# A change to a kernel

A Trainium2 kernel in Tile for eight cores. Each change is traced through the code before it is run; then its result is given, and at the end why.

## The inputs

From the reference program:

~~~python
D_MODEL = 1024
BATCH = 1
SEQ = 256
DEPTH = 1
DEC_BATCH = 1
DEC_SEQ = 2048
PAST_LEN = 256
GRID_W = 64
CONV_DIM = 512
CONV_WIDTH = 31
N_HEADS = 8
QK_NOPE = 64
QK_ROPE = 32
V_DIM = 64
Q_LORA = 256
KV_LORA = 128
N_EXPERTS = 16
EXPERT_FF = 512
EC_FACTOR = 2
ROPE_BASE = 10000.0
Q_BLOCK = 128
EPS = 1e-6
IN_SIZES = (2 * CONV_DIM, Q_LORA, KV_LORA, QK_ROPE, 2 * D_MODEL)
IN_COLS = sum(IN_SIZES)
IN_SPLITS = tuple(int(s) for s in np.cumsum(IN_SIZES)[:-1])
kernel_name = 'hybrid_conformer_mla_ec_moe_diffusion_step'
~~~

The reference program's inputs, by name, type and shape, before any split over the cores:

~~~text
x_prompt: bfloat16 [1, 256, 1024]
x_sample: bfloat16 [1, 2048, 1024]
cache_ckv: bfloat16 [1, 1, 256, 128]
cache_kpe: bfloat16 [1, 1, 256, 32]
c: bfloat16 [1, 1024]
c_ctx: bfloat16 [1024]
w_ada: bfloat16 [1, 1024, 6144]
b_ada: bfloat16 [1, 6144]
norm1: bfloat16 [1, 1024]
w_in: bfloat16 [1, 1024, 3488]
conv_dw: bfloat16 [1, 31, 512]
conv_dw_b: bfloat16 [1, 512]
conv_ln_g: bfloat16 [1, 512]
conv_ln_b: bfloat16 [1, 512]
w_conv_out: bfloat16 [1, 512, 1024]
q_norm: bfloat16 [1, 256]
w_qb: bfloat16 [1, 256, 768]
kv_norm: bfloat16 [1, 128]
w_kvb: bfloat16 [1, 128, 1024]
w_o_mla: bfloat16 [1, 512, 1024]
w_out: bfloat16 [1, 1024, 1024]
norm2: bfloat16 [1, 1024]
w_router: bfloat16 [1, 1024, 16]
w_e_gate: bfloat16 [1, 16, 1024, 512]
w_e_up: bfloat16 [1, 16, 1024, 512]
w_e_down: bfloat16 [1, 16, 512, 1024]
final_norm: bfloat16 [1024]
~~~

## The kernel

This version passes the check below. Parts that the changes do not touch are left out, as marked.

~~~python
import numpy as np
import ml_dtypes
import concourse.bass as bass
from concourse.libnrt import PhysicalAddress
from concourse.replica_groups import get_dma_mask_from_physical, logical_to_physical_core_id
from concourse import mybir
F32 = mybir.dt.float32
F32R = mybir.dt.float32r
F16 = mybir.dt.float16
BF16 = mybir.dt.bfloat16
I32 = mybir.dt.int32
U32 = mybir.dt.uint32
AF = mybir.ActivationFunctionType
OP = mybir.AluOpType
AX = mybir.AxisListType
ALL = ("core_a", "core_b", "hbm")
GROUPS = [list(range(8))]
EPS = 1e-6
def input_shard_spec():
    return {
        "w_ada": (None, None, ALL),
        "b_ada": (None, ALL),
        "w_qb": (None, None, ALL),
        "w_kvb": (None, None, ALL),
        "w_e_gate": (None, ALL, None, None),
        "w_e_up": (None, ALL, None, None),
        "w_e_down": (None, ALL, None, None),
    }
def _tables():
    n, half = 2048, 16
    rows = n // 64
    r = np.repeat(np.arange(rows), 64).astype(np.float32)
    c = np.tile(np.arange(64), rows).astype(np.float32)
    fr = (10000.0 ** (-np.arange(0, half, 2, dtype=np.float32) / half)).astype(np.float32)
    ar, ac = r[:, None] * fr, c[:, None] * fr
    cos = np.concatenate([np.cos(ar), np.cos(ar), np.cos(ac), np.cos(ac)], 1).astype(np.float32)
    sin = np.concatenate([-np.sin(ar), np.sin(ar), -np.sin(ac), np.sin(ac)], 1).astype(np.float32)
    tok = np.concatenate([cos, sin], 1)
    return tok, np.ascontiguousarray(tok.T)
def kernel(tc, ins, outs, dbg=None):
    nc = tc.nc
    P = 128
# ... lines 43 to 66 left out
    NR = 4
# ... lines 68 to 71 left out
    caps = np.tile(np.array([256.0, 32.0], np.float32), (128, 1))
# ... lines 73 to 87 left out
    with es:
        const = es.enter_context(tc.tile_pool(name="const", bufs=1))
        dram = es.enter_context(tc.tile_pool(name="dram", bufs=1, space=bass.MemoryType.DRAM))
        ps = es.enter_context(tc.tile_pool(name="ps", bufs=4, space=bass.MemoryType.PSUM))
        wk = es.enter_context(tc.tile_pool(name="wk", bufs=2))
        arena = es.enter_context(tc.tile_pool(name="arena", bufs=1))
        def A(shape, dt, off, name):
            return arena.tile(shape, dt, name=name, offset=off)
        R2, R3, R4, R5, R6, R7, R8, R9, R10 = 55808, 88064, 103936, 112128, 122304, 135456, 144672, 149792, 157984
        def mmt(shape=None, dt=F32):
            return ps.tile(shape or [P, 512], dt, tag="mm", bufs=4, name="mmt")
        def dump(name, ap, eng=None):
            if dbg is not None and name in dbg:
                (eng or nc.sync).dma_start(dbg[name], ap)
        V, S, G, T = nc.vector, nc.scalar, nc.gpsimd, nc.tensor
        id32 = const.tile([P, P], F32, name="id32")
        id16 = const.tile([P, P], F16, name="id16")
        idbf = const.tile([P, P], BF16, name="idbf")
        vrows = const.tile([64, P], BF16, name="vrows")
# ... lines 107 to 114 left out
        nc.sync.dma_start(vrows[8:16, :], ins["c_ctx"][:].rearrange("(k p) -> k p", p=P))
        nc.scalar.dma_start(idbf[:], c_idbf[:, :])
        nc.sync.dma_start(vrows[16:24, :], ins["norm1"][0, :].rearrange("(k p) -> k p", p=P))
        nc.scalar.dma_start(vrows[24:30, :], ins["b_ada"][0, :].rearrange("(k p) -> k p", p=P))
# ... lines 119 to 122 left out
        dwr = const.tile([31, 512], BF16, name="dwr")
# ... lines 124 to 134 left out
        nc.sync.dma_start(id32[:], c_id32[:, :])
        nc.sync.dma_start(id16[:], c_id16[:, :])
        nc.sync.dma_start(winA[:, :, 1024:1440], wisrc[:, :, 1024:1440])
        qkg = const.tile([P, 384], BF16, name="qkg")
        nc.sync.dma_start(qkg[:, 0:256], ins["q_norm"][0:1, :].broadcast_to([P, 256]))
        nc.sync.dma_start(qkg[:, 256:384], ins["kv_norm"][0:1, :].broadcast_to([P, 128]))
        rtok = const.tile([P, 3, 64], F32, name="rtok")
# ... lines 142 to 144 left out
        mask = const.tile([P, 2], F32, name="mask")
        nc.sync.dma_start(mask[:], c_msk[bass.ds(pid, 1), :, :].rearrange("o p t -> (o p) t"))
        wkv = const.tile([P, 128], BF16, name="wkv")
        nc.sync.dma_start(wkv[:], ins["w_kvb"][0])
        wqr = const.tile([P, 2, 96], BF16, name="wqr")
        nc.sync.dma_start(wqr[:], ins["w_qb"][0].rearrange("(k p) c -> p k c", p=P))
        cck = const.tile([P, 2, 128], BF16, name="cck")
        nc.sync.dma_start(cck[:], ins["cache_ckv"][0, 0].rearrange("(a p) f -> p a f", p=P))
        ckp = const.tile([P, 2, 32], BF16, name="ckp")
# ... lines 154 to 157 left out
        nc.sync.dma_start(rfeat[64:128, :], c_feat[:, :])
        wco = A([P, 4, 1024], BF16, R4, "wco")
        for q4 in range(4):
            c0 = 1440 + q4 * 512
# ... lines 162 to 164 left out
        partS = dram.tile([2048, 1024], BF16, name="partS")
        partP = dram.tile([256, 1024], BF16, name="partP")
        zt = const.tile([P, 512], BF16, name="zt")
# ... lines 168 to 170 left out
        onesh = const.tile([P, P], F16, name="onesh")
        V.memset(onesh[:], 1.0 / 512)
        onesb = const.tile([P, P], BF16, name="onesb")
        V.memset(onesb[:], 1.0 / 512)
        epst = const.tile([P, 1], F32, name="epst")
        V.memset(epst[:], EPS)
        negh = const.tile([P, 4], F32, name="negh")
        V.memset(negh[:], -0.5)
        pv = mmt([P, 512], BF16)
        T.transpose(pv[:, 0:64], vrows[:], idbf[0:64, 0:64])
        vc = const.tile([P, 64], F32, name="vc")
        V.tensor_copy(vc[:], pv[:, 0:64])
        sg = wk.tile([P, 16], F32, name="sg")
        S.activation(sg[:], vc[:, 0:16], AF.Tanh, scale=0.5)
        sl = wk.tile([P, 16], F32, name="sl")
        V.scalar_tensor_tensor(sl[:], sg[:], 1.0, vc[:, 0:16], OP.add, OP.mult)
        V.tensor_scalar(sl[:], sl[:], 0.5, None, OP.mult)
        st = const.tile([P, 8, 4], F16, name="st")
# ... lines 189 to 195 left out
        mtmp = wk.tile([P, 6, 4], F32, name="mtmp")
        V.tensor_copy(mtmp[:].rearrange("p a b -> p (a b)"), pm[:, 0:24])
        mloc = const.tile([P, 6, 2], F32, name="mloc")
        V.tensor_tensor(mloc[:], mtmp[:, :, 0:2], mtmp[:, :, 2:4], OP.add)
        V.tensor_tensor(mloc[:], mloc[:], vc[:, 24:30].unsqueeze(2).to_broadcast([P, 6, 2]), OP.add)
        mall = const.tile([P, 8, 12], F32, name="mall")
        with tc.collective(replica_groups=GROUPS, shared_outs=[mall[:]], sems=1) as cc:
            (recv,) = cc.sems
            inc = cc.remote_dma_broadcast_einops(mall[:], mloc[:].rearrange("p a b -> p (a b)"), remote_sem=recv, repeat="R p f -> S p R f")
            cc.wait_inc(recv, inc, acquire=[mall[:]])
        ss = const.tile([P, 4], F32, name="ss")
        V.memset(ss[:], 1.0)
        rs = const.tile([P, 4], F32, name="rs")
        xT = A([P, 8, 348], F32, R2 + 18432, "xT")
        xs = [None] * 3
        for t in (1, 0, 2):
            n = 128 if t < 2 else 92
            junk = wk.tile([P, 1024], BF16, name="junk", bufs=1)
            S.activation(junk[0:n, :], xt[0:n, t, :], AF.Square, accum_out=ss[0:n, t:t + 1])
        G.tensor_scalar(rs[:], ss[:], 1.0 / 1024, EPS, OP.mult, OP.add)
        G.tensor_tensor(rs[:], rs[:], negh[:], OP.pow)
# ... lines 217 to 220 left out
        for k in range(8):
            px = mmt()
            for t in range(3):
                n = 128 if t < 2 else 92
                T.transpose(px[:, t * 128:t * 128 + n], xs[t][0:n, k * 128:(k + 1) * 128], id32[0:n, 0:n])
            (S.copy if k % 2 else V.tensor_copy)(xT[:, k, :], px[:, 0:348])
        mv = mall[:].rearrange("p r (j w) -> p (r j) w", w=2)
        a1 = const.tile([P, 8, 2], F32, name="a1")
# ... lines 229 to 232 left out
        for k in range(8):
            htmp = wk.tile([P, 288], F32, name="htmp")
            for (a, b, w) in ((0, 62, 1), (62, 348, 0)):
                V.tensor_scalar(hh[:, k, a:b], xT[:, k, a:b], a1[:, k, w:w + 1], sh1[:, k, w:w + 1], OP.mult, OP.add)
            for (a, b, w) in ((30, 62, 1), (62, 318, 0)):
                S.activation(htmp[:, a - 30:b - 30], xT[:, k, a:b], AF.Identity, bias=sh1[:, k, w:w + 1], scale=a1[:, k, w:w + 1])
            G.tensor_tensor(hl[:, k, :], htmp[:], hh[:, k, 30:318], OP.subtract)
        for (a, m) in ((0, 0), (15, 1), (318, 0), (333, 1)):
# ... lines 241 to 243 left out
        TT = ((0, 32), (32, 128), (160, 128))
        kvout = const.tile([32, 160], BF16, name="kvout")
        qs = const.tile([P, 6], F32, name="qs")
        V.memset(qs[:], 1.0)
        qr = const.tile([P, 6], F32, name="qr")
        pqs = [ps.tile([P, 512], F32, tag=tg, bufs=2, name="pq") for tg in ("o", "o", "st")]
        for t, (o, n) in enumerate(TT):
            for k in range(8):
                T.matmul(pqs[t][0:n, 0:416], hh[:, k, 30 + o:30 + o + n], winA[:, k, 1024:1440], start=(k == 0), stop=False)
        qkvs = []
        for t, (o, n) in enumerate(TT):
            pq = pqs[t]
            for k in range(8):
                T.matmul(pq[0:n, 0:416], hl[:, k, o:o + n], winA[:, k, 1024:1440], start=False, stop=(k == 7))
            qkv = A([P, 416], F32, R2 + 6144 + t * 1664, f"qkv{t}")
            V.tensor_copy(qkv[0:n, :], pq[0:n, 0:416])
            junk = wk.tile([P, 1024], BF16, name="junk", bufs=1)
            S.activation(junk[0:n, 0:256], pq[0:n, 0:256], AF.Square, accum_out=qs[0:n, 2 * t:2 * t + 1])
            S.activation(junk[0:n, 256:384], pq[0:n, 256:384], AF.Square, accum_out=qs[0:n, 2 * t + 1:2 * t + 2], scale=float(2 ** 0.5))
            qkvs.append(qkv)
        for t, (o, n) in enumerate(TT):
            c = slice(2 * t, 2 * t + 2)
            G.tensor_scalar(qr[:, c], qs[:, c], 1.0 / 256, EPS, OP.mult, OP.add)
            G.tensor_tensor(qr[:, c], qr[:, c], negh[:, 0:2], OP.pow)
# ... lines 268 to 273 left out
            ksw = wk.tile([P, 32], F32, name="ksw")
# ... lines 275 to 288 left out
            pt3 = pt[:, 0:384].rearrange("p (b c) -> p b c", b=3)[:, :, 0:n]
            S.copy(snd[:, 0:3, o:o + n], pt3)
            S.copy(snd[64:96, 6, o:o + n], pt[0:32, 384:384 + n])
            V.tensor_tensor(snd[:, 3:6, o:o + n], pt3, snd[:, 0:3, o:o + n], OP.subtract)
            V.tensor_tensor(snd[96:128, 6, o:o + n], pt[0:32, 384:384 + n], snd[64:96, 6, o:o + n], OP.subtract)
        gat = A([P, 8, 7, 288], F16, R2, "gat")
        kvd = dram.tile([32, 8, 160], BF16, name="kvd")
# ... lines 296 to 302 left out
        for ch in range(4):
            T.transpose(pdw[:, ch * 32:ch * 32 + 31], dwr[:, ch * 128:(ch + 1) * 128], idbf[0:31, 0:31])
        dwT = const.tile([P, 4, 32], BF16, name="dwT")
        V.tensor_scalar(dwT[:, :, 0:31], pdw[:, 0:128].rearrange("p (a b) -> p a b", a=4)[:, :, 0:31], 0.5, None, OP.mult)
        hgb = const.tile([P, 8], F32, name="hgb")
        V.tensor_scalar(hgb[:], vc[:, 34:42], 0.5, None, OP.mult)
        diags = []
        for ch in range(4):
            dg = A([P, 31, 128], BF16, (R3, R3 + 7936, R7, R3)[ch], f"diag{ch}")
            diags.append(dg)
            G.tensor_tensor(dg[:], idbf[:].unsqueeze(1).to_broadcast([P, 31, 128]), dwT[:, ch, 0:31].unsqueeze(2).to_broadcast([P, 31, 128]), OP.mult)
        vt = A([P, 4, 348], F16, R6, "vt")
        cv = A([P, 4, 288], F32, R6 + 2784, "cv")
        cvh = A([P, 4, 288], F16, R6 + 9696, "cvh")
        for ch in range(4):
            pb = mmt()
            for k in range(8):
                T.matmul(pb[:, 0:348], winA[:, k, 512 + ch * 128:640 + ch * 128], hh[:, k, :], start=(k == 0), stop=(k == 7))
            sgb = wk.tile([P, 348], F32, name="sgb", bufs=1)
            S.activation(sgb[:], pb[:, 0:348], AF.Tanh, scale=0.5)
            pa = mmt()
            for k in range(8):
# ... lines 325 to 327 left out
        def conv_taps():
            for ch in range(4):
                pc = ps.tile([P, 512], F32, tag="o", bufs=2, name="pc")
                for tap in range(31):
                    T.matmul(pc[:, 0:318], diags[ch][:, tap, :], vt[:, ch, tap:tap + 318], start=(tap == 0), stop=(tap == 30))
                    if tap % 4 == 3:
                        yield
                S.activation(cv[:, ch, 0:32], pc[:, 0:32], AF.Identity, bias=vc[:, 30 + ch:31 + ch])
                S.activation(cv[:, ch, 32:288], pc[:, 62:318], AF.Identity, bias=vc[:, 30 + ch:31 + ch])
                V.tensor_copy(cvh[:, ch, :], cv[:, ch, :])
                yield
        cs = A([P, 4, 288], F16, R6 + 9696, "cs")
        def conv_norm():
            pmu = mmt()
            for ch in range(4):
                T.matmul(pmu[:, 0:288], onesh[:], cvh[:, ch, :], start=(ch == 0), stop=(ch == 3))
            sqb = A([P, 4, 288], BF16, R6 + 7392, "sqb")
            V.tensor_tensor(cv[:], cv[:], pmu[:, 0:288].unsqueeze(1).to_broadcast([P, 4, 288]), OP.subtract)
            S.activation(sqb[:], cv[:], AF.Square)
            yield
            yield
            pva = mmt()
            for ch in range(4):
                T.matmul(pva[:, 0:288], onesb[:], sqb[:, ch, :], start=(ch == 0), stop=(ch == 3))
            lr = A([P, 288], F32, R6 + 12000, "lr")
            S.activation(lr[:], pva[:, 0:288], AF.Sqrt, bias=epst[:, 0:1])
            V.reciprocal(lr[:], lr[:])
            V.tensor_tensor(cv[:], cv[:], lr[:].unsqueeze(1).to_broadcast([P, 4, 288]), OP.mult)
# ... lines 356 to 362 left out
        mrow = const.tile([P, 2, 48], F32, name="mrow")
        V.tensor_copy(mrow[:], mv.rearrange("p g w -> p w g"))
        t2 = wk.tile([P, 2, 8], F32, name="t2")
# ... lines 366 to 371 left out
        mr = const.tile([96, P], F32, name="mr")
        V.tensor_copy(mr[:], pr[0:96, 0:128])
        mr16 = const.tile([96, P], F16, name="mr16")
        V.tensor_copy(mr16[:], pr[0:96, 0:128])
        mdram = dram.tile([2, 48, P], F32, name="mdram")
        nc.sync.dma_start(mdram[:].rearrange("w g p -> (w g) p"), mr[:])
        mdram16 = dram.tile([2, 48, P], F16, name="mdram16")
        nc.sync.dma_start(mdram16[:].rearrange("w g p -> (w g) p"), mr16[:])
        wq = const.tile([P, 2, 128], BF16, name="wq")
# ... lines 381 to 383 left out
        KA = A([97, 2560], F32R, 0, "KA")
        QA = A([97, 2304], F32R, 10240, "QA")
        ckT = A([P, 256], BF16, 19456, "ckT")
        ckP = A([P, 2, 8, 32], F16, 19968, "ckP")
        VA = A([P, 20, 128], F16, R8, "VA")
# ... lines 389 to 391 left out
        id32r = const.tile([P, P], F32R, name="id32r")
        V.tensor_copy(id32r[:], id32[:])
        one1 = const.tile([P, 1], F32, name="one1")
        V.memset(one1[:], 1.0)
        pck = mmt([P, 1024], BF16)
        for a in range(2):
            T.transpose(pck[:, a * 128:(a + 1) * 128], cck[:, a, :], idbf[:])
            T.transpose(pck[0:32, 256 + a * 128:384 + a * 128], ckp[:, a, :], idbf[:])
        V.tensor_copy(ckT[:], pck[:, 0:256])
        S.copy(KA[64:96, 0:256], pck[0:32, 256:512])
        pk = mmt()
        T.matmul(pk[0:64, 0:256], wkv[:, 0:64], ckT[:], start=True, stop=True)
        S.copy(KA[0:64, 0:256], pk[0:64, 0:256])
        for h in range(2):
            G.tensor_copy(ckP[:, h, :, :], gat[:, :, 2 + 3 * h, 0:32])
        def cpr(h, a=0, n=256):
            return ckP[:, h, :, :].rearrange("p a b -> p (a b)")[:, a:a + n]
        QS = QA[:, 0:2048].rearrange("p (b r t) -> p r b t", b=4, r=8)
        def build_k(m):
# ... lines 411 to 421 left out
            for h in range(2):
                T.matmul(pk[0:64, 0:n], wkv[:, 0:64], srcs[h], start=(h == 0), stop=(h == 1))
            S.copy(KA[0:64, c0:c0 + n], pk[0:64, 0:n])
            V.tensor_tensor(dpe, pe_[0], pe_[1], OP.add)
        def build_q(m):
# ... lines 427 to 434 left out
            if m < 4:
                for r in range(2):
                    (S.copy if r else V.tensor_copy)(QS[0:64, 2 * m + r, :, :], pq[0:64, r * 256:r * 256 + 256].rearrange("p (b t) -> p b t", b=4))
                qm = wk.tile([P, 512], F32, name="qm", bufs=1)
                V.tensor_tensor(qm[64:128, :], pq[64:128, :], rfeat[64:128, m * 512:m * 512 + 512], OP.mult)
# ... lines 440 to 442 left out
            else:
                S.copy(QA[0:96, 2048:2304], pq[0:96, 0:256])
        def build_v(g):
            pvv = mmt()
            cnt = 8 if g < 2 else 4
            for i in range(cnt):
# ... lines 449 to 451 left out
                elif ch < 18:
                    r, hf = (ch - 2) // 2, (ch - 2) % 2
                    lhs = gat[:, r, 2, 32 + hf * 128:160 + hf * 128]
                else:
                    lhs = cpr(0, (ch - 18) * 128, 128)
                T.matmul(pvv[:, i * 64:(i + 1) * 64], lhs, wkv[:, 64:128], start=True, stop=True)
            V.tensor_copy(VA[:, g * 8:g * 8 + cnt, 0:64], pvv[:, 0:cnt * 64].rearrange("p (a b) -> p a b", a=cnt))
        cg = A([P, 8, 288], F16, R7, "cg")
        ga = A([P, 8, 288], F16, R7 + 4608, "ga")
        def gate(j):
            pg = mmt()
            for k in range(8):
                T.matmul(pg[:, 0:288], winG[:, k, j * 128:128 + j * 128], hh[:, k, 30:318], start=(k == 0), stop=(k == 7))
            S.activation((cg if j < 8 else ga)[:, j % 8, :], pg[:, 0:288], AF.Tanh, scale=0.5)
        def wco_unit(j):
            pg = mmt()
            for k in range(4):
                T.matmul(pg[:, 0:288], wco[:, k, j * 128:(j + 1) * 128], cs[:, k, :], start=(k == 0), stop=(k == 3))
            V.scalar_tensor_tensor(cg[:, j, :], cg[:, j, :], 1.0, pg[:, 0:288], OP.add, OP.mult)
# ... lines 471 to 483 left out
        def gates():
            for j in range(16):
                gate(j)
                yield
        def wcos():
            for j in range(8):
                wco_unit(j)
                yield
        def chain(*gens):
            for g in gens:
                yield from g
        def merge(*streams):
            live = [[g, n, 0] for g, n in streams]
            while live:
                st_ = min(live, key=lambda z: z[2] / z[1])
                try:
                    next(st_[0])
                    st_[2] += 1
                except StopIteration:
                    live.remove(st_)
        def view(t_, a, t):
            o, n = TT[t]
            return t_[:, a * o:a * o + a * n].rearrange("p (a f) -> p a f", a=a)
        def pass1(b):
            tiles = range(16, 18) if b == 4 else range(4 * b, 4 * b + 4)
            keysets = [(2304, 256)] if b == 4 else [(i * 512, 512 if i < 4 else 256) for i in range(5)]
            for z in tiles:
                mx = wk.tile([P, 5], F32, name="mx", bufs=3)
                for i, (k0, n) in enumerate(keysets):
                    p1 = mmt()
                    T.matmul(p1[:, 0:n], QA[0:96, z * 128:z * 128 + 128], KA[0:96, k0:k0 + n], start=True, stop=True)
                    V.tensor_reduce(mx[:, i:i + 1], p1[:, 0:n], AX.X, OP.max)
                    yield
                V.tensor_reduce(Z[:, z, 96:97], mx[:, 0:len(keysets)], AX.X, OP.max, negate=True)
            n = 128 * len(tiles)
            pz = mmt()
            for i, z in enumerate(tiles):
                T.matmul(pz[0:97, i * 128:(i + 1) * 128], Z[:, z, :], id16[:], start=True, stop=True)
            S.copy(QA[96:97, b * 512:b * 512 + n], pz[96:97, 0:n])
            yield
        def pass2(b, odst):
            chunks = range(18, 20) if b == 4 else range(18)
            n = 256 if b == 4 else 512
            po = ps.tile([P, 512], F32, tag="o", bufs=2, name="po")
            pend = []
            def pv(last):
                ch, pe, first = pend.pop(0)
                T.matmul(po[:, 0:n], VA[:, ch, :], pe[:, 0:n], start=first, stop=last)
            for i, ch in enumerate(chunks):
                pS = ps.tile([P, 512], F32, tag="st", bufs=2, name="pS")
                T.matmul(pS[:, 0:n], KA[:, ch * 128:(ch + 1) * 128], QA[:, b * 512:b * 512 + n], start=True, stop=True)
                pe = wk.tile([P, 512], F16, name="pe", bufs=4)
                S.activation(pe[:, 0:n], pS[:, 0:n], AF.Exp)
                pend.append((ch, pe, i == 0))
                if len(pend) > 1:
                    pv(False)
                yield
            pv(True)
            yield
            epi.append(epilogue(b, n, po, odst))
        def epilogue(b, n, po, odst):
            nq = n // 128
            srow = wk.tile([65, 512], F32, name="srow", bufs=1)
            S.copy(srow[64:65, 0:n], po[64:65, 0:n])
            yield
            pr_ = mmt()
            for i in range(nq):
                T.matmul(pr_[:, i:i + 1], srow[64:65, i * 128:(i + 1) * 128], one1[64:65, 0:1], start=True, stop=True)
            rc4 = wk.tile([P, 4], F32, name="rc4")
            V.reciprocal(rc4[:, 0:nq], pr_[:, 0:nq])
            rrep = wk.tile([P, 4, 64], F32R, name="rrep", bufs=1)
# ... lines 555 to 557 left out
            for i in range(nq):
                T.matmul(pb_[0:64, i * 128:(i + 1) * 128], rrep[:, i, :], id32r[:], start=True, stop=True)
            rc = wk.tile([64, 512], F32, name="rc", bufs=1)
            S.copy(rc[:, 0:n], pb_[0:64, 0:n])
            V.tensor_tensor(odst, po[0:64, 0:n].rearrange("p (a b) -> p a b", a=8), rc[:, 0:n].rearrange("p (a b) -> p a b", a=8), OP.mult)
            yield
        def exchange_o(t):
            src, dst = view(osb, 8, t), view(oal, 8, t)
            with tc.collective(replica_groups=GROUPS, shared_outs=[dst], sems=1) as cc:
                (s0,) = cc.sems
                inc = cc.remote_dma_broadcast_einops(dst, src, remote_sem=s0, rearrange="R p S f -> S p R f")
                cc.wait_inc(s0, inc, acquire=[dst])
        def tail(t):
            o, n = TT[t]
            w = 1 if t == 0 else 0
            o8, o4 = view(oal, 8, t), view(oap, 4, t)
# ... lines 574 to 576 left out
            for g in range(2):
# ... lines 578 to 581 left out
                aog = wk.tile([P, 4, 128], F32, name="aog", bufs=1)
# ... lines 583 to 587 left out
            junk = wk.tile([P, 1024], BF16, name="junk", bufs=1)
            for hf in range(2):
                po = mmt()
                for k in range(8):
                    T.matmul(po[0:n, :], mix[:, k, o:o + n], wout[:, k, hf * 512:(hf + 1) * 512], start=(k == 0), stop=(k == 7))
                c = slice(hf * 512, (hf + 1) * 512)
                V.tensor_tensor(x2[0:n, t, c], po[0:n, :], rowv["g1", w][0:n, c], OP.mult)
                V.tensor_tensor(x2[0:n, t, c], x2[0:n, t, c], xm[0:n, t, c], OP.add)
                S.activation(junk[0:n, c], x2[0:n, t, c], AF.Square, accum_out=s2[0:n, 2 * t + hf:2 * t + hf + 1])
                yield
            V.tensor_tensor(r2[0:n, t:t + 1], s2[0:n, 2 * t:2 * t + 1], s2[0:n, 2 * t + 1:2 * t + 2], OP.add)
# ... lines 599 to 601 left out
            for g in (0, 1):
                ph = mmt()
                for b in range(4):
                    T.transpose(ph[:, b * 128:b * 128 + n], x2[0:n, t, (g * 4 + b) * 128:(g * 4 + b + 1) * 128], id32[0:n, 0:n])
                p3 = ph[:].rearrange("p (b c) -> p b c", b=4)[:, :, 0:n]
                S.copy(x2T[:, g * 4:g * 4 + 4, 0:n], p3)
                yield
            h2 = A([P, 1024], F32, 47616, f"h2_{t}")
            h2b = wk.tile([P, 1024], BF16, name="h2b", tag="b2k")
            for hf in range(2):
                c = slice(hf * 512, (hf + 1) * 512)
                V.scalar_tensor_tensor(h2[0:n, c], x2[0:n, t, c], r2[0:n, t:t + 1], rowv["A2", w][0:n, c], OP.mult, OP.mult)
                if hf == 0:
                    pl = mmt()
                    for k in range(8):
                        T.matmul(pl[0:n, 0:16], x2T[:, k, 0:n], wrA[:, w, k, :], start=(k == 0), stop=(k == 7))
                    yield
                V.tensor_tensor(h2b[0:n, c], h2[0:n, c], rowv["B2", w][0:n, c], OP.add)
            lg = wk.tile([P, 16], F32, name="lg")
            V.scalar_tensor_tensor(lg[0:n, :], pl[0:n, 0:16], r2[0:n, t:t + 1], cstT[0:n, w * 16:w * 16 + 16], OP.mult, OP.add)
            nc.sync.dma_start(h2d_in[t][:, :], h2b[0:n, :])
            yield
            nm = wk.tile([P, 2], F32, name="nm")
            V.tensor_reduce(nm[0:n, 0:1], lg[0:n, :], AX.X, OP.max, negate=True)
            ex = wk.tile([P, 16], F32, name="ex")
            S.activation(ex[0:n, :], lg[0:n, :], AF.Exp, bias=nm[0:n, 0:1], accum_out=nm[0:n, 1:2])
            V.reciprocal(nm[0:n, 1:2], nm[0:n, 1:2])
            V.tensor_scalar(ex[0:n, :], ex[0:n, :], nm[0:n, 1:2], None, OP.mult)
            ex3 = wk.tile([P, 16, 3], BF16, name="ex3")
            for i in range(3):
                V.tensor_copy(ex3[0:n, :, i], ex[0:n, :])
                if i < 2:
                    V.tensor_tensor(ex[0:n, :], ex[0:n, :], ex3[0:n, :, i], OP.subtract)
            yield
            yield
            pt = mmt([P, 1024], BF16)
            T.transpose(pt[0:48, 0:n], ex3[0:n, :, :].rearrange("p a b -> p (a b)"), idbf[0:n, 0:n])
            V.tensor_copy(affT[:, o:o + n], pt[0:48, 0:n])
            yield
        def gather_h2(t):
            n = TT[t][1]
            dst = h2dP[:]
            with tc.collective(replica_groups=GROUPS, shared_outs=[dst], sems=1) as cc:
                (s0,) = cc.sems
                inc = cc.remote_dma_broadcast_einops(dst, h2d_in[t][:, :], remote_sem=s0, repeat="R t d -> S (R t) d")
                cc.wait_inc(s0, inc, acquire=[dst])
        def ov(t, b):
            return view(osb, 8, t) if t == 0 else view(osb, 8, t)[:, :, (b % 2) * 64:(b % 2) * 64 + 64]
        def run(g):
            for _ in g:
                pass
        def rest(t):
            yield from tail(t)
            if t == 0:
                gather_h2(t)
            yield
        taps = conv_taps()
        for _ in range(17):
            next(taps)
        merge((taps, 17), (kvq(), 13))
        lp = es.enter_context(tc.tile_pool(name="lp", bufs=1))
# ... lines 663 to 669 left out
        wr = lp.tile([P, 8, 16], BF16, name="wr")
        nc.sync.dma_start(wr[:], ins["w_router"][0].rearrange("(k p) c -> p k c", p=P))
        wr32 = lp.tile([P, 8, 16], F32, name="wr32")
        G.tensor_copy(wr32[:], wr[:])
        wrA = lp.tile([P, 2, 8, 16], F32, name="wrA")
# ... lines 675 to 679 left out
        crow = lp.tile([1, 160], F32, name="crow")
        V.memset(crow[:, 32:160], 1.0)
        V.tensor_copy(crow[:, 0:32], pcs[0:1, 0:32])
        pcs2 = mmt()
        T.matmul(pcs2[:, 0:32], crow[:, 32:160], crow[:, 0:32], start=True, stop=True)
        cstT = lp.tile([P, 32], F32, name="cstT")
        V.tensor_copy(cstT[:], pcs2[:, 0:32])
        rowv = {}
        for (nm, g0, dt, off) in (("g1", 16, F16, R3 + 8192), ("A2", 32, F32, R9), ("B2", 24, F32, R3), ("g2", 40, F16, R9 + 8192)):
            for w in range(2):
                sz = 4096 if dt == F32 else 2048
                rt_ = A([P, 1024], dt, off + w * sz, f"{nm}{w}")
                rowv[nm, w] = rt_
                src = (mdram if dt == F32 else mdram16)[w:w + 1, g0:g0 + 8, :].rearrange("w g p -> w (g p)")
                nc.sync.dma_start(rt_[:], src.broadcast_to([P, 1024]))
        triT = lp.tile([P, 384], BF16, name="triT")
        nc.sync.dma_start(triT[:], c_tri[:, :])
        selT = lp.tile([P, 256], F32, name="selT")
        nc.sync.dma_start(selT[:], c_sel[:, :])
        bselT = lp.tile([6, 130], BF16, name="bselT")
        nc.sync.dma_start(bselT[:], c_bsel[:, :])
        pstT = lp.tile([P, NR], I32, name="pstT")
        nc.sync.dma_start(pstT[:], c_pst[:, :])
        capT = lp.tile([P, 2], F32, name="capT")
        nc.sync.dma_start(capT[:], c_caps[:, :])
        payT = lp.tile([P, 18, 2, 4], F16, name="payT")
        payS = lp.tile([P, 18, 2], F16, name="payS")
# ... lines 707 to 709 left out
        iot = lp.tile([P, 256], F16, name="iot")
        G.iota(iot[:], [[1, 256]], base=0, channel_multiplier=0, allow_small_or_imprecise_dtypes=True)
        Z = A([P, 18, 97], F16, R3 + 12288, "Z")
        G.memset(Z[:], 0.0)
        p1s = chain(pass1(4), pass1(0), pass1(1), pass1(2), pass1(3))
        def take(g, n):
            for _ in range(n):
                try:
                    next(g)
                except StopIteration:
                    return
                yield
        merge((chain(conv_norm(), gates(), wcos()), 29), (take(p1s, 36), 36))
        we = []
        def load_w(e, which):
            off = ((23040, 31232, 39424), (47616, 0, 8192))[e][which]
            nm = ("w_e_gate", "w_e_up", "w_e_down")[which]
            t_ = A([P, 8, 512] if which < 2 else [P, 4, 1024], BF16, off, f"we{e}{which}")
            if e == 1:
                G.tensor_copy(t_[0:6, 0, 0:1], af[:, 0, 0:1])
            nc.sync.dma_start(t_[:], ins[nm][0, e].rearrange("(k p) c -> p k c", p=P))
            return t_
        we.append([load_w(0, i) for i in range(3)])
        fnb = A([P, 1024], BF16, R4 + 28672, "fnb")
        nc.sync.dma_start(fnb[:], ins["final_norm"][:].unsqueeze(0).broadcast_to([P, 1024]))
        osb = A([64, 8 * 288], F16, R4 + 12288, "osb")
        oal = A([64, 8 * 288], F16, R4 + 16896, "oal")
        oap = A([P, 4 * 288], F16, R4 + 21504, "oap")
        mix = A([P, 8, 288], F16, R4 + 23808, "mix")
        x2 = A([P, 3, 1024], F32, R4, "x2")
        s2 = lp.tile([P, 6], F32, name="s2")
        V.memset(s2[:], 1.0)
        r2 = lp.tile([P, 4], F32, name="r2")
        h2d_in = [dram.tile([n, 1024], BF16, name=f"h2d_in{t}") for t, (o, n) in enumerate(TT)]
        h2dS = dram.tile([2048, 1024], BF16, name="h2dS")
        h2dP = dram.tile([256, 1024], BF16, name="h2dP")
        affT = lp.tile([48, 288], BF16, name="affT")
        epi = []
        def flush():
            yield
            while epi:
                yield from epi.pop(0)
        def ex_o(t):
            yield from flush()
            exchange_o(t)
            yield
# ... lines 756 to 758 left out
        merge((pass2(2, ov(2, 2)), 19), (take(p1s, 99), 10), (chain(ex_o(1), rest(0)), 25))
        merge((pass2(3, ov(2, 3)), 19), (chain(flush(), rest(1)), 22))
        run(ex_o(2))
        run(tail(2))
        nc.sync.dma_start(outs[2][0, 0].rearrange("(r t) f -> t r f", r=8), kvd[:, :, 0:128])
        nc.sync.dma_start(outs[3][0, 0].rearrange("(r t) f -> t r f", r=8), kvd[:, :, 128:160])
        dump("x2", x2[:])
        af = A([6, 8, 288], BF16, R7 + 4608, "af")
        with tc.collective(replica_groups=GROUPS, shared_outs=[af[:], h2dS[0:1024, :], h2dS[1024:2048, :]], sems=3) as cc:
            i0 = cc.remote_dma_broadcast_einops(af[:], affT[:], remote_sem=cc.sems[0], rearrange="R (S a) f -> S a R f")
            cc.wait_inc(cc.sems[0], i0, acquire=[af[:]])
            for t in (1, 2):
                dst = h2dS[(t - 1) * 1024:t * 1024, :]
                i1 = cc.remote_dma_broadcast_einops(dst, h2d_in[t][:, :], remote_sem=cc.sems[t], repeat="R t d -> S (R t) d")
                cc.wait_inc(cc.sems[t], i1, acquire=[dst])
        ye = [None] * 3
        ye[0] = A([P, 2, 1024], BF16, 16384, "ye0")
        we.append([load_w(1, i) for i in range(3)])
        afb = A([P, 8, 288], F32, R2, "afb")
        afh = A([P, 8, 288], BF16, R7, "afh")
        for r in range(8):
            pb = mmt()
            T.matmul(pb[:, 0:288], bselT[:, 0:128], af[:, r, :], start=True, stop=True)
            V.tensor_copy(afh[:, r, :], pb[:, 0:288].bitcast(BF16).rearrange("p (f two) -> p f two", two=2)[:, :, 1])
            S.copy(afb[:, r, :], pb[:, 0:288])
        pk = mmt()
        afp = lp.tile([6, 256], BF16, name="afp")
        G.tensor_copy(afp[:].rearrange("p (r t) -> p r t", r=8), af[:, :, 0:32])
        for ch in range(18):
            if ch < 16:
                src = af[:, ch // 2, 32 + (ch % 2) * 128:160 + (ch % 2) * 128]
            else:
                src = afp[:, (ch - 16) * 128:(ch - 15) * 128]
            T.matmul(pk[:, ch * 2:ch * 2 + 2], src, bselT[:, 128:130], start=True, stop=True)
        afk = lp.tile([P, 18, 2], F32, name="afk")
        V.tensor_copy(afk[:].rearrange("p a b -> p (a b)"), pk[:, 0:36])
        lo = lp.tile([P, 2], I32, name="lo")
        V.memset(lo[:], 0)
        cj = A([P, 8, 256], BF16, R2 + 25600, "cj")
        cjp = wk.tile([P, 8, 32], BF16, name="cjp", bufs=1)
        for i in range(NR):
            th = wk.tile([P, 2], I32, name="th")
            V.tensor_tensor(th[:], lo[:], pstT[:, i:i + 1].to_broadcast([P, 2]), OP.add)
            thf = th[:].bitcast(F32)
            cnt = wk.tile([P, 2], F32, name="cnt")
            src = afh if i < 2 else afb
            G.tensor_scalar(cjp[:], src[:, :, 0:32], thf[:, 1:2], None, OP.is_ge)
            V.tensor_scalar(cj[:], src[:, :, 32:288], thf[:, 0:1], None, OP.is_ge, OP.add, accum_out=cnt[:, 0:1])
            V.tensor_reduce(cnt[:, 1:2], cjp[:].rearrange("p a b -> p (a b)"), AX.X, OP.add)
            se = wk.tile([P, 2], BF16, name="se")
            V.tensor_tensor(se[:], cnt[:], capT[:], OP.is_ge)
            pn = mmt()
            T.matmul(pn[:, 0:2], triT[:, 256:384], se[:], start=True, stop=True)
            dl = wk.tile([P, 2], I32, name="dl")
            V.tensor_scalar(dl[:], pn[:, 0:2], float(1 << (24 - 6 * i)), None, OP.mult)
            V.tensor_tensor(lo[:], lo[:], dl[:], OP.add)
        pth = mmt()
        for e in range(2):
            T.matmul(pth[:, e * 2:e * 2 + 2], selT[:, e * 128:(e + 1) * 128], lo[:].bitcast(F32), start=True, stop=True)
        thr = lp.tile([P, 2, 2], F32, name="thr")
        V.tensor_copy(thr[:].rearrange("p a b -> p (a b)"), pth[:, 0:4])
        mk = lp.tile([P, 18, 2], BF16, name="mk")
        V.tensor_tensor(mk[:, 0:16, :], afk[:, 0:16, :], thr[:, :, 0].unsqueeze(1).to_broadcast([P, 16, 2]), OP.is_ge)
        V.tensor_tensor(mk[:, 16:18, :], afk[:, 16:18, :], thr[:, :, 1].unsqueeze(1).to_broadcast([P, 2, 2]), OP.is_ge)
        exc = lp.tile([P, 18, 2], BF16, name="exc")
        V.memset(exc[:], 0.0)
        ca = wk.tile([P, 16, 2], F32, name="ca")
        V.tensor_copy(ca[:], mk[:, 0:16, :])
        for sft in (1, 2, 4, 8):
            cb = wk.tile([P, 16, 2], F32, name="cb")
# ... lines 829 to 833 left out
        pp = mmt()
        T.matmul(pp[:, 0:36], triT[:, 0:128], mk[:].rearrange("p a b -> p (a b)"), start=True, stop=False)
        T.matmul(pp[:, 0:36], triT[:, 128:256], exc[:].rearrange("p a b -> p (a b)"), start=False, stop=True)
        pos = lp.tile([P, 18, 2], F32, name="pos")
        pf = pos[:].rearrange("p a b -> p (a b)")
# ... lines 839 to 843 left out
        ix = lp.tile([P, 6, 4], F32, name="ix")
        V.memset(ix[:], 0.0)
        idx = lp.tile([P, 6], I32, name="idx")
        val = lp.tile([P, 6], F32, name="val")
        for e in range(2):
            pidx = mmt()
            oh = A([P, 16, 256], F16, R2 + 9216 + e * 8192, f"oh{e}")
            ohp = lp.tile([P, 2, 32], F16, name="ohp", tag=f"ohp{e}")
            for ch in range(16):
                V.tensor_scalar(oh[:, ch, :], iot[:], pos[:, ch, e:e + 1], None, OP.is_equal)
            for ch in range(2):
                V.tensor_scalar(ohp[:, ch, :], iot[:, 0:32], pos[:, 16 + ch, e:e + 1], None, OP.is_equal)
            for hf in range(2):
                for ch in range(16):
                    T.matmul(pidx[:, hf * 4:hf * 4 + 4], oh[:, ch, hf * 128:(hf + 1) * 128], payT[:, ch, e, :], start=(ch == 0), stop=(ch == 15))
            for ch in range(2):
                T.matmul(pidx[0:32, 8:12], ohp[:, ch, :], payT[:, 16 + ch, e, :], start=(ch == 0), stop=(ch == 1))
            V.tensor_copy(ix[:, 3 * e:3 * e + 2, :].rearrange("p a b -> p (a b)"), pidx[:, 0:8])
            V.tensor_copy(ix[0:32, 3 * e + 2, :], pidx[0:32, 8:12])
            c = slice(3 * e, 3 * e + 3)
            V.scalar_tensor_tensor(idx[:, c], ix[:, c, 0], 64.0, ix[:, c, 1], OP.mult, OP.add)
            V.tensor_tensor(val[:, c], ix[:, c, 2], ix[:, c, 3], OP.add)
        for e in range(2):
            wg_, wu_, wd_ = we[e]
            xgT = A([P, 8, 288], BF16, R7 + e * 4608, f"xgT{e}")
            groups = [(3 * e + 2, 32, 256), (3 * e, 128, 0), (3 * e + 1, 128, 128)]
            for (g, n, c0) in groups:
                xg = A([P, 1024], BF16, R4 + 12288 + g * 2048, f"xg{g}")
                nc.gpsimd.indirect_dma_start(out=xg[0:n, :], out_offset=None, in_=(h2dP if n == 32 else h2dS)[:], in_offset=bass.IndirectOffsetOnAxis(ap=idx[0:n, g:g + 1].bitcast(U32), axis=0))
                for hb in range(2):
                    px = mmt([P, 1024], BF16)
                    for b in range(4):
                        T.transpose(px[:, b * 128:b * 128 + n], xg[0:n, (hb * 4 + b) * 128:(hb * 4 + b + 1) * 128], idbf[0:n, 0:n])
                    p3 = px[:, 0:512].rearrange("p (b c) -> p b c", b=4)[:, :, 0:n]
                    (V.tensor_copy if hb else S.copy)(xgT[:, hb * 4:hb * 4 + 4, c0:c0 + n], p3)
            ac = A([P, 4, 288], BF16, R8 + e * 2304, f"ac{e}")
            for j in range(4):
                pg = mmt()
                pu = mmt()
                for k in range(8):
                    T.matmul(pg[:, 0:288], wg_[:, k, j * 128:(j + 1) * 128], xgT[:, k, :], start=(k == 0), stop=(k == 7))
                for k in range(8):
                    T.matmul(pu[:, 0:288], wu_[:, k, j * 128:(j + 1) * 128], xgT[:, k, :], start=(k == 0), stop=(k == 7))
                sl_ = wk.tile([P, 288], F32, name="sl_")
                S.activation(sl_[:], pg[:, 0:288], AF.Silu)
                V.tensor_tensor(ac[:, j, :], sl_[:], pu[:, 0:288], OP.mult)
                if j == 0:
                    ye[1 + e] = A([P, 8, 1024], BF16, (R2, 23040)[e], f"ye{1 + e}")
            for (g, n, c0) in groups:
                ysb = A([P, 1024], BF16, R3 + 512 + g * 2048, f"ysb{g}")
                for hf in range(2):
                    py = mmt()
                    for k in range(4):
                        T.matmul(py[0:n, :], ac[:, k, c0:c0 + n], wd_[:, k, hf * 512:(hf + 1) * 512], start=(k == 0), stop=(k == 3))
                    if hf:
                        V.tensor_scalar(ysb[0:n, 512:1024], py[0:n, :], val[0:n, g:g + 1], None, OP.mult)
                    else:
                        S.activation(ysb[0:n, 0:512], py[0:n, :], AF.Copy, scale=val[0:n, g:g + 1])
                nc.gpsimd.indirect_dma_start(out=(partP if n == 32 else partS)[:], out_offset=bass.IndirectOffsetOnAxis(ap=idx[0:n, g:g + 1].bitcast(U32), axis=0), in_=ysb[0:n, :], in_offset=None, compute_op=(OP.add if e == 1 else OP.bypass))
        s3 = lp.tile([P, 6], F32, name="s3")
        ORD = (1, 2, 0)
        recv = [A([P, 8, 1024], BF16, (39424, R2 + 16384, 0)[t], f"recv{t}") for t in range(3)]
        nn = [TT[t][1] for t in range(3)]
        shared = [recv[t][0:nn[t]] for t in ORD] + [ye[t][:] for t in ORD]
        with tc.collective(replica_groups=GROUPS, shared_outs=shared, sems=6) as cc:
            inc = [None] * 6
            for t in ORD:
                src = partP[:] if t == 0 else partS[(t - 1) * 1024:t * 1024, :]
                inc[t] = cc.remote_dma_broadcast_einops(recv[t][0:nn[t]], src, remote_sem=cc.sems[t], rearrange="R (S t) d -> S t R d")
            for t in ORD:
                o, n = TT[t]
                w = 1 if t == 0 else 0
                cc.wait_inc(cc.sems[t], inc[t], acquire=[recv[t][0:n]])
                tm = A([P, 1024], F32, (R3, R9, R9 + 4096)[t], f"tm{t}")
                yo = ye[t][:, 0, :]
                junk = wk.tile([P, 1024], BF16, name="junk", bufs=1)
                for hf in range(2):
                    c = slice(hf * 512, (hf + 1) * 512)
                    pc = mmt()
                    for r in range(8):
                        T.matmul(pc[0:n, :], idbf[0:n, 0:n], recv[t][0:n, r, c], start=(r == 0), stop=(r == 7))
                    V.tensor_tensor(tm[0:n, c], pc[0:n, :], rowv["g2", w][0:n, c], OP.mult)
                    V.tensor_tensor(tm[0:n, c], tm[0:n, c], x2[0:n, t, c], OP.add)
                    S.activation(junk[0:n, c], tm[0:n, c], AF.Square, accum_out=s3[0:n, 2 * t + hf:2 * t + hf + 1])
                rr = wk.tile([P, 1], F32, name="rr")
                V.tensor_tensor(rr[0:n, :], s3[0:n, 2 * t:2 * t + 1], s3[0:n, 2 * t + 1:2 * t + 2], OP.add)
                S.activation(rr[0:n, :], rr[0:n, :], AF.Sqrt, scale=1.0 / 1024, bias=epst[0:n, 0:1])
                V.reciprocal(rr[0:n, :], rr[0:n, :])
                V.tensor_tensor(tm[0:n, 0:512], tm[0:n, 0:512], fnb[0:n, 0:512], OP.mult)
                S.activation(yo[0:n, 0:512], tm[0:n, 0:512], AF.Copy, scale=rr[0:n, 0:1])
                V.scalar_tensor_tensor(yo[0:n, 512:1024], tm[0:n, 512:1024], rr[0:n, 0:1], fnb[0:n, 512:1024], OP.mult, OP.mult)
                for arm in tc.SwitchCoreId([mybir.EngineType.Pool], n=128):
                    me = arm.logical % 8
                    root = arm.logical - me
                    root_phys = logical_to_physical_core_id(root, arm.node_id_4)
                    if me:
                        pa = PhysicalAddress.from_phys(root_phys, node_id=arm.node_id_4)
                        yd = ye[0][32 * (me % 4):32 * (me % 4) + 32, me // 4, :] if t == 0 else ye[t][:, me, :]
                        cc.remote_dma(yd, yo[0:n, :], remote_sem=cc.sems[3 + t], pid=pa.pnc, routing_id=pa.rid, dma_engine_mask=get_dma_mask_from_physical(int(arm) % 128, root_phys))
                    else:
                        total = sum(bin(get_dma_mask_from_physical(logical_to_physical_core_id(root + r, arm.node_id_4), root_phys)).count("1") for r in range(1, 8))
                        cc.wait_inc(cc.sems[3 + t], total, acquire=[ye[t][:]])
            with tc.If(pid_sp == 0):
                for t in ORD:
                    if t == 0:
                        nc.sync.dma_start(outs[0][0].rearrange("(a p) d -> p a d", a=2), ye[0][:])
                    else:
                        dst = outs[1][0].rearrange("(r t) d -> t r d", r=8)[(t - 1) * 128:t * 128]
                        nc.sync.dma_start(dst[:, 0:4], ye[t][:, 0:4])
                        nc.sync.dma_start(dst[:, 4:8], ye[t][:, 4:8])
~~~

## The check

Each version is built for the chip and then run in the instruction-level simulator with its race detector on. The run must end, and the outputs must be finite and agree with the reference within bounds. A version can fail by a data race, a semaphore race, a deadlock, NaN or inf, wrong values, a read of memory that it has not written, or a refusal by the build. The simulator fills memory that was never written with NaN and refuses most reads of bytes that still belong to an earlier tile. Tile gives a tile its slot at its first write; tiles of one tag take their slots in the order in which the code first writes them, while other ready work may be reordered; a deadlock over slots is found when the kernel is built.

## Change 1, to the kernel above

~~~diff
--- before.py
+++ after.py
@@ -638,6 +638,10 @@
             T.transpose(pt[0:48, 0:n], ex3[0:n, :, :].rearrange("p a b -> p (a b)"), idbf[0:n, 0:n])
             V.tensor_copy(affT[:, o:o + n], pt[0:48, 0:n])
             yield
+        def keep_warm(n):
+            pw = mmt()
+            for _ in range(n):
+                T.matmul(pw[:], id16[:], rowv["g2", 0][:, 0:512], start=True, stop=True)
         def gather_h2(t):
             n = TT[t][1]
             dst = h2dP[:]
@@ -776,11 +780,16 @@
         we.append([load_w(1, i) for i in range(3)])
         afb = A([P, 8, 288], F32, R2, "afb")
         afh = A([P, 8, 288], BF16, R7, "afh")
+        x2r = [[A([P, 512], F32R, ((20480, R3 + 12800)[hf] if t == 0 else R4 + 18432 + (t - 1) * 4096 + hf * 2048), f"x2r{t}{hf}") for hf in range(2)] for t in range(3)]
         for r in range(8):
             pb = mmt()
             T.matmul(pb[:, 0:288], bselT[:, 0:128], af[:, r, :], start=True, stop=True)
             V.tensor_copy(afh[:, r, :], pb[:, 0:288].bitcast(BF16).rearrange("p (f two) -> p f two", two=2)[:, :, 1])
             S.copy(afb[:, r, :], pb[:, 0:288])
+        for t in range(3):
+            n = TT[t][1]
+            for hf in range(2):
+                S.copy(x2r[t][hf][0:n, :], x2[0:n, t, hf * 512:(hf + 1) * 512])
         pk = mmt()
         afp = lp.tile([6, 256], BF16, name="afp")
         G.tensor_copy(afp[:].rearrange("p (r t) -> p r t", r=8), af[:, :, 0:32])
@@ -863,12 +872,13 @@
             c = slice(3 * e, 3 * e + 3)
             V.scalar_tensor_tensor(idx[:, c], ix[:, c, 0], 64.0, ix[:, c, 1], OP.mult, OP.add)
             V.tensor_tensor(val[:, c], ix[:, c, 2], ix[:, c, 3], OP.add)
+        keep_warm(24)
         for e in range(2):
             wg_, wu_, wd_ = we[e]
             xgT = A([P, 8, 288], BF16, R7 + e * 4608, f"xgT{e}")
             groups = [(3 * e + 2, 32, 256), (3 * e, 128, 0), (3 * e + 1, 128, 128)]
             for (g, n, c0) in groups:
-                xg = A([P, 1024], BF16, R4 + 12288 + g * 2048, f"xg{g}")
+                xg = A([P, 1024], BF16, R4 + 12288 + (g % 3) * 2048, f"xg{g}")
                 nc.gpsimd.indirect_dma_start(out=xg[0:n, :], out_offset=None, in_=(h2dP if n == 32 else h2dS)[:], in_offset=bass.IndirectOffsetOnAxis(ap=idx[0:n, g:g + 1].bitcast(U32), axis=0))
                 for hb in range(2):
                     px = mmt([P, 1024], BF16)
@@ -895,11 +905,13 @@
                     py = mmt()
                     for k in range(4):
                         T.matmul(py[0:n, :], ac[:, k, c0:c0 + n], wd_[:, k, hf * 512:(hf + 1) * 512], start=(k == 0), stop=(k == 3))
-                    if hf:
-                        V.tensor_scalar(ysb[0:n, 512:1024], py[0:n, :], val[0:n, g:g + 1], None, OP.mult)
-                    else:
-                        S.activation(ysb[0:n, 0:512], py[0:n, :], AF.Copy, scale=val[0:n, g:g + 1])
+                    c = slice(hf * 512, (hf + 1) * 512)
+                    V.scalar_tensor_tensor(ysb[0:n, c], py[0:n, :], val[0:n, g:g + 1], rowv["g2", 1 if n == 32 else 0][0:n, c], OP.mult, OP.mult)
                 nc.gpsimd.indirect_dma_start(out=(partP if n == 32 else partS)[:], out_offset=bass.IndirectOffsetOnAxis(ap=idx[0:n, g:g + 1].bitcast(U32), axis=0), in_=ysb[0:n, :], in_offset=None, compute_op=(OP.add if e == 1 else OP.bypass))
+        sqd = lp.tile([1, 1], F32, name="sqd")
+        S.activation(sqd[:], ac[0:1, 3, 0:1], AF.Square)
+        S.activation(sqd[:], sqd[:], AF.Sqrt, bias=epst[0:1, 0:1])
+        keep_warm(44)
         s3 = lp.tile([P, 6], F32, name="s3")
         ORD = (1, 2, 0)
         recv = [A([P, 8, 1024], BF16, (39424, R2 + 16384, 0)[t], f"recv{t}") for t in range(3)]
@@ -920,18 +932,17 @@
                 for hf in range(2):
                     c = slice(hf * 512, (hf + 1) * 512)
                     pc = mmt()
+                    T.matmul(pc[0:n, :], id32r[0:n, 0:n], x2r[t][hf][0:n, :], start=True, stop=False)
                     for r in range(8):
-                        T.matmul(pc[0:n, :], idbf[0:n, 0:n], recv[t][0:n, r, c], start=(r == 0), stop=(r == 7))
-                    V.tensor_tensor(tm[0:n, c], pc[0:n, :], rowv["g2", w][0:n, c], OP.mult)
-                    V.tensor_tensor(tm[0:n, c], tm[0:n, c], x2[0:n, t, c], OP.add)
-                    S.activation(junk[0:n, c], tm[0:n, c], AF.Square, accum_out=s3[0:n, 2 * t + hf:2 * t + hf + 1])
+                        T.matmul(pc[0:n, :], idbf[0:n, 0:n], recv[t][0:n, r, c], start=False, stop=(r == 7))
+                    S.activation(junk[0:n, c], pc[0:n, :], AF.Square, accum_out=s3[0:n, 2 * t + hf:2 * t + hf + 1])
+                    V.tensor_tensor(tm[0:n, c], pc[0:n, :], fnb[0:n, c], OP.mult)
                 rr = wk.tile([P, 1], F32, name="rr")
                 V.tensor_tensor(rr[0:n, :], s3[0:n, 2 * t:2 * t + 1], s3[0:n, 2 * t + 1:2 * t + 2], OP.add)
                 S.activation(rr[0:n, :], rr[0:n, :], AF.Sqrt, scale=1.0 / 1024, bias=epst[0:n, 0:1])
                 V.reciprocal(rr[0:n, :], rr[0:n, :])
-                V.tensor_tensor(tm[0:n, 0:512], tm[0:n, 0:512], fnb[0:n, 0:512], OP.mult)
                 S.activation(yo[0:n, 0:512], tm[0:n, 0:512], AF.Copy, scale=rr[0:n, 0:1])
-                V.scalar_tensor_tensor(yo[0:n, 512:1024], tm[0:n, 512:1024], rr[0:n, 0:1], fnb[0:n, 512:1024], OP.mult, OP.mult)
+                V.tensor_scalar(yo[0:n, 512:1024], tm[0:n, 512:1024], rr[0:n, 0:1], None, OP.mult)
                 for arm in tc.SwitchCoreId([mybir.EngineType.Pool], n=128):
                     me = arm.logical % 8
                     root = arm.logical - me
~~~

### Trace

1. The hunks, in diff order.
 - `keep_warm(n)`: one "mm" PSUM tile `pw`, with n matmuls of `id16` against `rowv["g2", 0]`.
 - `x2r`: six F32R [128, 512] arena tiles at hand-picked offsets, filled by six `S.copy` from `x2`.
 - `keep_warm(24)` before the expert loop.
 - `xg`: offset goes from `g * 2048` to `(g % 3) * 2048`.
 - `ysb`: both halves now come from one VectorE instruction that also multiplies by `rowv["g2", …]`.
 - `sqd`: a 1x1 tile in `lp` with two ScalarE activations, followed by `keep_warm(44)`.
 - Final combine: an F32R identity matmul of `x2r` opens the group in `pc`, the eight `recv` matmuls follow with `start=False`, `Square` reads `pc`, and `tm = pc * fnb`.
 - Last scaling: `yo` upper half becomes `tensor_scalar` by `rr`.

2. `keep_warm`. Are operands and output legal? `id16` is F16 [128,128], `rowv["g2",0]` is F16 [128,1024] sliced to 512, and `pw` is F32 [128,512], exactly one 2 KiB bank. The row was filled over all 128 partitions by `nc.sync.dma_start(rt_[:], src.broadcast_to([P, 1024]))`. Each matmul has `start=True, stop=True`, so nothing accumulates. The Trainium skill's PSUM page says matmuls on TensorE start and complete in program order, so 24 or 44 rewrites of one bank stay ordered. `pw` has no reader; its release depends only on those matmuls, so the four "mm" slots keep rotating. The function is called only after `rowv` has been filled.

3. Does `g2` still hold its bytes at all its new reads? It lies at R9+8192 = 157984, with 2048 per row, ending at 162080. `tm1` is R9..R9+4096 and `tm2` is R9+4096..R9+8192 = 157984. The ranges meet without overlap, and the new reads come earlier than the old ones anyway.

4. `x2r` offsets against what is live from the copies to the combine.
 - t=0, hf=0: 20480..22528. `ye0` is 16384 + 4096 = 20480, ending where it begins; `we00` starts at 23040, as does `ye2`; `recv0` covers 0..16384. The older `ckP` ends at 20992 and is last used by the attention builds.
 - t=0, hf=1: R3+12800..R3+14848. The last `ysb`, g=5, covers R3+512+10240 = R3+10752 to R3+12800. `Z` (R3+12288 to R3+15780) is last used in pass1. `tm0` covers R3..R3+4096, and `recv2` ends at 72192+16384 = 88576 = R3+512.
 - t=1: R4+18432..R4+22528; t=2: R4+22528..R4+26624. `oal` ends at R4+21504, `oap` at R4+23808, `mix` at R4+28416; these printed names are used by the exchanges and tails, all earlier in program order. `fnb` starts at R4+28672.

5. Old `xg` slots reached R4+24576 and would have hit `x2r`. Now `g % 3` gives 2, 0, 1 for e=0 (g=2,0,1) and again 2, 0, 1 for e=1 (g=5,3,4), ending at R4+18432, which is the first `x2r` byte. Could sharing hang? `xg5` needs `xg2` released, which needs only the e=0 transposes. These need PSUM slots and the e=0 gather, all earlier in program order. There is no path back to an e=1 instruction. A gather may start later, but no cycle forms.

6. Who writes `x2r` before it is read? For t=0, rows 0:32; for t=1 and 2, rows 0:128. The combine reads `x2r[t][hf][0:n, :]` with the same n. `x2` itself is written in `tail` at `x2[0:n, t, c]` for both halves and all three t, with `run(tail(2))` before the copies. The copy writes an F32R tile through ScalarE, as `S.copy(KA[0:64, c0:c0 + n], …)` does for another F32R matmul operand.

7. The accumulation group in `pc`. For hf=0, t=1: F32R, K=128, M=128, N=512, `start=True`; then r=0 with `start=False`, r=3 likewise, r=7 with `stop=True`. The first matmul covers the same 512 columns and n partitions as the rest, so every has_written bit is set by the opener. For t=0, n=32 throughout, one quadrant. Both operands of the opener are F32R, and the others are bf16 pairs; the accumulator is fp32 in either case. The Trainium skill does not say that operand types must agree along a group. `id32r` is in `const`, never overwritten.

8. Is the arithmetic the same? Before: `g2 * sum(recv) + x2`, then norm and `fnb`. Now each expert row is scaled by `g2` before the scatter, and the sum plus `x2` appears in `pc`. `x2` enters once, outside the r loop. Does the row choice match? Groups with n=32 go to `partP`, which feeds t=0, where w=1; the new index `1 if n == 32 else 0` gives that. Others feed t=1,2 with w=0. `g2` varies along columns only, and the slice `c` is the same on both sides, so it commutes with the sums over experts and ranks. bf16 rounding of the product has the same relative size as before. F32R may cost some bits of `x2`; scores already go through F32R, and the result is a normalised output.

9. `scalar_tensor_tensor` for `ysb`: one PSUM tensor (`py`), one F16 SBUF tensor, and a [n,1] F32 scalar; output is bf16 in SBUF. The VectorE limit of one PSUM tensor input holds, with all starts at partition 0. ScalarE `Square` and VectorE `tensor_tensor` both read `pc`: Tile serializes two engines on one bank, so no collision.

10. Final scaling: `tm = pc * fnb` for both halves, then `yo = tm * rr`. `fnb` is applied exactly once per half; the removed lines applied it once too. `s3` takes its squares from `pc`, before `fnb`, as before.

11. `sqd`: reads `ac[0:1, 3, 0:1]` of e=1, written at j=3. `Square`, then `Sqrt(x + 1e-6)`, is finite, and nothing else reads it. It adds a few bytes to `lp`, whose total cannot be formed here.

12. Weighing. No fault was followed to an end. The riskiest new access is the F32R `x2r` read in the mixed group, especially the 32x32 case and the hand-placed bytes; `(g % 3) * 2048` and the written rows 0:n close it. Residual risk lies in unseen arena tiles and builder rules for F32R. The forecast is that the version passes.

Verdict before the run: it passes the check (chance of passing: 84 in 100).

### Result

The version passed the check.

## Why change 1 passed

A near version deadlocked:

~~~text
concourse.bass_interp.DeadlockException: Deadlock detected!
Tile x2r_2436 (needed by I-2437, InstTensorCopy from kernel.py::786) is waiting for a slot of tag 'offset=122304 bytes=12288 bufs=1 align_bytes=32' of pool 'arena' (bufs=1); live tiles on the bytes of that tag's free slots: fnb_1386.
Tile recv2_3150 (needed by I-3151, InstRemoteDMABroadcastHostgenTriggerAnt from kernel.py::919) is waiting for a slot of tag 'offset=0 bytes=16384 bufs=1 align_bytes=32' of pool 'arena' (bufs=1); live tiles on the bytes of that tag's free slots: we11_2428, we12_2431.
[cut]
~~~

From that version to this one:

~~~diff
--- before.py
+++ after.py
@@ -781,8 +781,5 @@
         afb = A([P, 8, 288], F32, R2, "afb")
         afh = A([P, 8, 288], BF16, R7, "afh")
-        x2r = A([P, 3, 1024], F32R, R6, "x2r")
-        for t in range(3):
-            n = TT[t][1]
-            S.copy(x2r[0:n, t, :], x2[0:n, t, :])
+        x2r = [[A([P, 512], F32R, ((20480, R3 + 12800)[hf] if t == 0 else R4 + 18432 + (t - 1) * 4096 + hf * 2048), f"x2r{t}{hf}") for hf in range(2)] for t in range(3)]
         for r in range(8):
             pb = mmt()
@@ -790,4 +787,8 @@
             V.tensor_copy(afh[:, r, :], pb[:, 0:288].bitcast(BF16).rearrange("p (f two) -> p f two", two=2)[:, :, 1])
             S.copy(afb[:, r, :], pb[:, 0:288])
+        for t in range(3):
+            n = TT[t][1]
+            for hf in range(2):
+                S.copy(x2r[t][hf][0:n, :], x2[0:n, t, hf * 512:(hf + 1) * 512])
         pk = mmt()
         afp = lp.tile([6, 256], BF16, name="afp")
@@ -878,5 +879,5 @@
             groups = [(3 * e + 2, 32, 256), (3 * e, 128, 0), (3 * e + 1, 128, 128)]
             for (g, n, c0) in groups:
-                xg = A([P, 1024], BF16, R4 + 12288 + g * 2048, f"xg{g}")
+                xg = A([P, 1024], BF16, R4 + 12288 + (g % 3) * 2048, f"xg{g}")
                 nc.gpsimd.indirect_dma_start(out=xg[0:n, :], out_offset=None, in_=(h2dP if n == 32 else h2dS)[:], in_offset=bass.IndirectOffsetOnAxis(ap=idx[0:n, g:g + 1].bitcast(U32), axis=0))
                 for hb in range(2):
@@ -932,5 +933,5 @@
                     c = slice(hf * 512, (hf + 1) * 512)
                     pc = mmt()
-                    T.matmul(pc[0:n, :], id32r[0:n, 0:n], x2r[0:n, t, c], start=True, stop=False)
+                    T.matmul(pc[0:n, :], id32r[0:n, 0:n], x2r[t][hf][0:n, :], start=True, stop=False)
                     for r in range(8):
                         T.matmul(pc[0:n, :], idbf[0:n, 0:n], recv[t][0:n, r, c], start=False, stop=(r == 7))
~~~

The change could most easily have broken where the six `x2r` tiles sit in the arena. In the near version, `x2r = A([P, 3, 1024], F32R, R6, "x2r")` covered 122304 to 134592, while `fnb` starts at R4 + 28672 = 132608. They shared 1984 bytes. `fnb` is read in the combine by `V.tensor_tensor(tm[0:n, c], pc[0:n, :], fnb[0:n, c], OP.mult)`, and `pc` is opened by the matmul that reads `x2r`. So the copy into `x2r` waited for `fnb` to be released, and `fnb` could not be released until that copy had run. The message names this pair: `x2r_2436` waits and `fnb_1386` is live. The second line, `recv2_3150` behind `we11_2428` and `we12_2431`, is likely a consequence of the stalled copy.

Now the t=1 and t=2 tiles cover 122368 to 130560, ending 2048 bytes below `fnb`. That range is free because `(g % 3) * 2048` keeps `xg` within 116224 to 122368. The t=0 tiles sit at 20480 to 22528 and 100864 to 102912, the second beginning where the last `ysb` ends. The deciding rule, from the message, is that a tile waits for every live tile on its bytes.

On a chip. No chip run of this version is shown, and a pass in the simulator leaves that open.

The trace in hindsight. The forecast was right. Step 4 decided it by setting the end R4+26624 against `fnb` at R4+28672, and step 5 by the `xg` range. Step 4 has two false labels. "`recv0` covers 0..16384": the tuple `(39424, R2 + 16384, 0)[t]` puts `recv2` there (the message gives offset=0 for it) and `recv0` at 39424 to 55808. "`recv2` ends at 72192+16384": that tile is `recv1`. The trace compared only the ranges 0..16384 and 72192..88576 and never 39424..55808, where `recv0` really lies; that range lies between the two t=0 tiles and meets no `x2r` tile, so no conclusion changes. The run settles for the simulator the doubts in steps 7, 8 and 12 about the F32R opener, its precision and the hand-placed bytes. Step 11 left the `lp` total unformed; the build accepted it.

To carry over. When a change adds a tile at a fixed arena offset, compare its byte range with every tile still live, and check whether that tile's last reader depends on the new tile: if it does, the overlap is a cycle, not a delay.
